# A change to a kernel

A Trainium2 kernel in Tile for eight cores. Each change is traced through the code before it is run; then its result is given, and at the end why.

## The inputs

From the reference program:

~~~python
D_MODEL = 1024
BATCH = 1
SEQ = 256
DEPTH = 2
DEC_BATCH = 1
DEC_SEQ = 2048
PAST_LEN = 256
GRID_W = 64
N_HEADS = 8
N_KV_HEADS = 2
HEAD_DIM = D_MODEL // 16
ATTN_W = N_HEADS * HEAD_DIM
KV_W = N_KV_HEADS * HEAD_DIM
CONV_W = D_MODEL // 4
POOL_W = D_MODEL // 4
POOL_WINDOWS = (2, 4, 8, 16)
POOL_GROUP = POOL_W // len(POOL_WINDOWS)
MIX_W = ATTN_W + CONV_W + POOL_W
SPLIT_SIZES = (ATTN_W, KV_W, KV_W, ATTN_W, CONV_W, CONV_W, CONV_W, CONV_W, POOL_W, POOL_W)
IN_W = sum(SPLIT_SIZES)
SPLIT_IDX = [int(i) for i in np.cumsum(SPLIT_SIZES)[:-1]]
CONV_K = 3
ROPE_THETA = 10000.0
Q_BLOCK = 128
EPS = 1e-6
kernel_name = "hybrid_dit_parallel_heads_step"
_drawn_inputs = setup_float32
def setup_float32(seed: int = 0) -> dict:
    key = jax.random.key(0)
    ks = jax.random.split(key, 20)
    f32 = jnp.float32
    nrm = lambda k, shape, s: jax.random.normal(k, shape, f32) * s
    return {
        "x_prompt": nrm(ks[0], (BATCH, SEQ, D_MODEL), 1.0),
        "x_sample": nrm(ks[1], (DEC_BATCH, DEC_SEQ, D_MODEL), 1.0),
        "cache_k": nrm(ks[2], (DEC_BATCH, DEPTH, PAST_LEN, N_KV_HEADS, HEAD_DIM), 1.0),
        "cache_v": nrm(ks[3], (DEC_BATCH, DEPTH, PAST_LEN, N_KV_HEADS, HEAD_DIM), 1.0),
        "c": nrm(ks[4], (DEC_BATCH, D_MODEL), 1.0),
        "c_ctx": nrm(ks[5], (D_MODEL,), 1.0),
        "norm_g": 1.0 + nrm(ks[6], (DEPTH, D_MODEL), 0.05),
        "w_ada": nrm(ks[7], (DEPTH, D_MODEL, 3 * D_MODEL), 0.5 * D_MODEL ** -0.5),
        "b_ada": nrm(ks[8], (DEPTH, 3 * D_MODEL), 0.02),
        "w_in": nrm(ks[9], (DEPTH, D_MODEL, IN_W), D_MODEL ** -0.5),
        "q_norm_g": 1.0 + nrm(ks[10], (DEPTH, HEAD_DIM), 0.05),
        "k_norm_g": 1.0 + nrm(ks[11], (DEPTH, HEAD_DIM), 0.05),
        "conv_w": nrm(ks[12], (DEPTH, CONV_K, CONV_W), CONV_K ** -0.5),
        "conv_b": nrm(ks[13], (DEPTH, CONV_W), 0.02),
        "pool_w": nrm(ks[14], (DEPTH, len(POOL_WINDOWS), POOL_GROUP, POOL_GROUP), POOL_GROUP ** -0.5),
        "pool_scale": 1.0 + nrm(ks[15], (DEPTH, POOL_W), 0.1),
        "w_out": nrm(ks[16], (DEPTH, MIX_W, D_MODEL), MIX_W ** -0.5),
        "final_g": 1.0 + nrm(ks[17], (D_MODEL,), 0.05),
    }
def setup_float32(seed=0):
    import zlib
    import numpy as np
    out = dict(_drawn_inputs(seed))
    spreads = {}
    factors = {'cache_k': 8.0, 'cache_v': 8.0, 'q_norm_g': 8.0, 'conv_b': 8.0, 'pool_scale': 4.511}
    for name, (base, spread) in spreads.items():
        noise = np.random.default_rng([zlib.crc32(name.encode()), seed]).standard_normal(out[name].shape)
        drawn = base * np.exp(spread * noise) if base else spread * noise
        out[name] = __import__('jax').numpy.asarray(drawn.astype(out[name].dtype))
    for name, factor in factors.items():
        out[name] = (out[name] * factor).astype(out[name].dtype)
    return out
def setup_inputs():
    return {k: jnp.asarray(v).astype(jnp.bfloat16) for k, v in setup_float32(0).items()}
~~~

## The kernel

This version passes the check below.

~~~python
import numpy as np
import ml_dtypes
from concourse import mybir
import concourse.bass as bass
ACT = mybir.ActivationFunctionType
ALU = mybir.AluOpType
AX = mybir.AxisListType
BF = mybir.dt.bfloat16
F32 = mybir.dt.float32
NC = 8
TS, TP = 256, 32
T = TS + TP
SM, PR = slice(TP, T), slice(0, TP)
SWAP = [i + 16 if i < 16 else i - 16 for i in range(32)]
SAFE = 60.0 * 8.0
EPS = 1e-6
GROUPS = [list(range(NC))]
CORES = ("core_a", "core_b", "hbm")
def input_shard_spec():
    return {
        "x_prompt": (None, CORES, None),
        "x_sample": (None, CORES, None),
        "w_ada": (None, None, CORES),
        "b_ada": (None, CORES),
    }
def _const_mats():
    ident = np.eye(128)
    ones = np.ones((128, 128))
    blk = np.kron(np.eye(2), np.ones((64, 64)))
    sel = np.zeros((128, 64))
    for h in range(4):
        for q in range(32):
            sel[h * 32 + q, (h // 2) * 32 + q] = 1.0
    return np.concatenate([ident, ones, blk, sel], axis=1).astype(ml_dtypes.bfloat16)
def _tables():
    n = 2048
    row = np.repeat(np.arange(n // 64), 64).astype(np.float32)
    col = np.tile(np.arange(64), n // 64).astype(np.float32)
    inv = 1.0 / (10000.0 ** (np.arange(0, 32, 2, dtype=np.float32) / 32))
    cs = np.zeros((128, 2, n), np.float32)
    for p in range(128):
        d = p % 64
        ang = (row if d < 32 else col) * inv[d % 16]
        cs[p, 0], cs[p, 1] = np.cos(ang), np.sin(ang) * (-1.0 if d % 32 < 16 else 1.0)
    cs = cs.reshape(128, 2, NC, TS).transpose(2, 0, 1, 3).reshape(NC * 128, 2 * TS)
    ic = np.zeros((NC, 128, 2, T), np.float32)
    for gi, win in enumerate((2, 4, 8, 16)):
        for nn, per, off in ((2048, TS, TP), (256, TP, 0)):
            t = np.arange(nn)
            lo = np.clip(t - win // 2, 0, nn - 1)
            hi = np.clip(t - win // 2 + win - 1, 0, nn - 1)
            iv = (1.0 / (hi - lo + 1)).astype(np.float32)
            for r in range(NC):
                ic[r, (gi % 2) * 64:(gi % 2) * 64 + 64, gi // 2, off:off + per] = iv[r * per:(r + 1) * per]
    return cs, ic.reshape(NC * 128, 2 * T)
def kernel(tc, ins, outs):
    nc = tc.nc
    o_yp, o_ys, o_nk, o_nv = outs
    mats_d = nc.inline_tensor(_const_mats(), name="k_mats")
    cs_np, ic_np = _tables()
    cs_d = nc.inline_tensor(cs_np, name="k_rope")
    ic_d = nc.inline_tensor(ic_np, name="k_icnt")
    def after(inst, dep, sync=False):
        kind = mybir.DependencyClass.Sync if sync else mybir.DependencyClass.NoSync
        tc.add_manual_dep(inst.ins, dep.ins.name, mybir.DependencyInfo(kind, mybir.DependencyReason.DATA),
                          reason="order")
    with (
        tc.sbuf_pool(name="cst", bufs=1) as cst,
        tc.sbuf_pool(name="wts", bufs=1) as wts,
        tc.sbuf_pool(name="lay", bufs=1) as lay,
        tc.sbuf_pool(name="wk", bufs=2) as wk,
        tc.psum_pool(name="pA", bufs=2) as pA,
        tc.psum_pool(name="pM", bufs=2) as pM,
        tc.psum_pool(name="pV", bufs=2) as pV,
    ):
        def psA(shape=(128, 2, 512), dt=F32):
            return pA.tile(list(shape), dt, name="psA", tag="A")
        def psM(shape=(128, 512), dt=F32):
            return pM.tile(list(shape), dt, name="psM", tag="M")
        def psV(shape=(128, 512), dt=F32):
            return pV.tile(list(shape), dt, name="psV", tag="V")
        nc.scalar.preload_act_table_set("natural_log_exp_and_others")
        cc2 = cst.tile([16, 128], BF, name="cc2")
        nc.sync.dma_start(out=cc2[0:8, :], in_=ins["c"].rearrange("o (b p) -> (o b) p", p=128))
        nc.scalar.dma_start(out=cc2[8:16, :], in_=ins["c_ctx"].rearrange("(b p) -> b p", p=128))
        mats = cst.tile([128, 448], BF, name="mats")
        nc.sync.dma_start(out=mats[:], in_=mats_d[:, :])
        wada = [wts.tile([128, 8, 384], BF, name="wada", tag="wada")]
        nc.scalar.dma_start(out=wada[0][:], in_=ins["w_ada"][0].rearrange("(k p) c -> p k c", p=128))
        xs = wts.tile([128, 2, 1024], BF, name="xs", tag="wY")
        nc.sync.dma_start(out=xs[:], in_=ins["x_sample"][0].rearrange("(b p) d -> p b d", p=128))
        xp = wts.tile([32, 1024], BF, name="xp", tag="w_out")
        nc.sync.dma_start(out=xp[:], in_=ins["x_prompt"][0])
        ident, ones, blk1, sel = mats[:, 0:128], mats[:, 128:256], mats[:, 256:384], mats[:, 384:448]
        vr = cst.tile([50, 128], BF, name="vr")
        for r0, n, ap in (
            (16, 6, ins["b_ada"].rearrange("l (b p) -> (l b) p", p=128)),
            (0, 16, ins["norm_g"].rearrange("l (b p) -> (l b) p", p=128)),
            (22, 12, ins["conv_w"].rearrange("l k (b p) -> (l k b) p", p=128)),
            (34, 4, ins["conv_b"].rearrange("l (b p) -> (l b) p", p=128)),
            (38, 4, ins["pool_scale"].rearrange("l (b p) -> (l b) p", p=128)),
            (42, 8, ins["final_g"].rearrange("(b p) -> b p", p=128)),
        ):
            nc.gpsimd.dma_start(out=vr[r0:r0 + n, :], in_=ap)
        vg = cst.tile([4, 64], BF, name="vg")
        nc.gpsimd.dma_start(out=vg[0:2, :], in_=ins["q_norm_g"][:, :])
        nc.gpsimd.dma_start(out=vg[2:4, :], in_=ins["k_norm_g"][:, :])
        pid = nc.partition_id()
        w_in = ins["w_in"]
        w_parts = {"kv": (512, 256), "q": (0, 512), "u": (2304, 256), "hc": (1280, 256), "cc": (1792, 256),
                   "za": (768, 512), "bc": (1536, 256), "zc": (2048, 256), "zp": (2560, 256)}
        w_place = {"u": ("wX", 0), "hc": ("wX", 256), "cc": ("wX", 512), "zp": ("wX", 768),
                   "za": ("wY", 0), "bc": ("wY", 512), "zc": ("wY", 768)}
        def load_w(l, W, big, names, gate=None):
            for nm in names:
                if nm == "out":
                    t = wts.tile([128, 8, 1024], BF, name="w_out", tag="w_out")
                    d = nc.sync.dma_start(out=t[:], in_=ins["w_out"][l].rearrange("(k p) c -> p k c", p=128))
                else:
                    c0, n = w_parts[nm]
                    tag, off = w_place.get(nm, (nm, 0))
                    if tag not in big:
                        size = 1024 if tag in ("wX", "wY") else n
                        big[tag] = wts.tile([128, 8, size], BF, name="w_" + tag, tag=tag)
                    t = big[tag][:, :, off:off + n]
                    d = nc.sync.dma_start(out=t, in_=w_in[l, :, c0:c0 + n].rearrange("(k p) c -> p k c", p=128))
                if gate is not None:
                    after(d, gate, sync=True)
                W[nm] = t
        eps_t = cst.tile([128, 1], F32, name="eps")
        nc.vector.memset(eps_t[:], EPS)
        pv = cst.tile([128, 54], F32, name="pv")
        ps = psM((128, 512), BF)
        nc.tensor.transpose(ps[:, 0:16], cc2[:, :], ident[0:16, 0:16])
        cf = cst.tile([128, 16], F32, name="cf")
        nc.vector.tensor_copy(cf[:], ps[:, 0:16])
        ec = cst.tile([128, 16], F32, name="ec")
        nc.scalar.activation(ec[:], cf[:], ACT.Exp, scale=-1.0)
        s2 = cst.tile([128, 16], F32, name="s2")
        nc.vector.tensor_scalar(ec[:], ec[:], 1.0, None, ALU.add)
        nc.vector.reciprocal(ec[:], ec[:])
        nc.vector.tensor_tensor(s2[:], cf[:], ec[:], ALU.mult)
        csil = cst.tile([128, 8, 2, 2], BF, name="csil")
        s2v = s2[:].rearrange("p (c b) -> p b c", c=2)
        nc.vector.tensor_copy(csil[:, :, 0, :], s2v)
        nc.vector.tensor_tensor(csil[:, :, 1, :], s2v, csil[:, :, 0, :], ALU.subtract)
        cwh = pv[:, 22:42]
        def params():
            ps = psM((128, 512), BF)
            nc.tensor.transpose(ps[:, 0:50], vr[:, :], ident[0:50, 0:50])
            nc.tensor.transpose(ps[0:64, 50:54], vg[:, :], ident[0:4, 0:4])
            nc.vector.tensor_copy(pv[:, 0:50], ps[:, 0:50])
            for hf in range(2):
                nc.vector.tensor_copy(pv[64 * hf:64 * hf + 64, 50:54], ps[0:64, 50:54])
        def modulation(l, first=False):
            ps = psM()
            for j in range(3):
                for k in range(8):
                    nc.tensor.matmul(ps[:, 4 * j:4 * j + 4], lhsT=wada[l][:, k, j * 128:(j + 1) * 128],
                                     rhs=csil[:, k, :, :].rearrange("p h c -> p (h c)"),
                                     start=(k == 0), stop=(k == 7))
            if first:
                params()
            pj = ps[:, 0:12].rearrange("p (j h c) -> p j h c", h=2, c=2)
            ml = cst.tile([128, 3, 2], F32, name=f"ml{l}")
            nc.vector.tensor_tensor(ml[:], pj[:, :, 0, :],
                                    pv[:, 16 + 3 * l:19 + 3 * l].unsqueeze(2).to_broadcast([128, 3, 2]), ALU.add)
            last = nc.vector.tensor_tensor(ml[:], pj[:, :, 1, :], ml[:], ALU.add)
            mod = cst.tile([128, 8, 6], F32, name=f"mod{l}")
            with tc.collective(replica_groups=GROUPS, shared_outs=[mod[:]], sems=1) as cc:
                (recv,) = cc.sems
                inc = cc.remote_dma_broadcast_einops(mod[:], ml[:].rearrange("p j c -> p (j c)"), remote_sem=recv,
                                                     repeat="R p f -> S p R f")
                cc.wait_inc(recv, inc, acquire=[mod[:]])
            m24 = mod[:].rearrange("p r (j c) -> p (r j) c", c=2)
            A = cst.tile([128, 8, 2], F32, name=f"A{l}")
            nc.vector.scalar_tensor_tensor(
                A[:], m24[:, 8:16, :], 1.0,
                pv[:, 8 * l:8 + 8 * l].unsqueeze(2).to_broadcast([128, 8, 2]), ALU.add, ALU.mult)
            return (A, m24[:, 0:8, :], m24[:, 16:24, :]), last
        m0, gate0 = modulation(0, first=True)
        mods = [m0]
        Ws, bigs = [{}, {}], [{}, {}]
        load_w(0, Ws[0], bigs[0], ["kv"])
        xT = cst.tile([128, 8, T], F32, name="xT")
        xps = []
        for hb in range(2):
            ps = psA((128, 4, 512), BF)
            for j in range(4):
                b = 4 * hb + j
                nc.tensor.transpose(ps[:, j, PR], xp[:, b * 128:(b + 1) * 128], ident[0:32, 0:32])
                for tb in range(2):
                    nc.tensor.transpose(ps[:, j, TP + tb * 128:TP + (tb + 1) * 128],
                                        xs[:, tb, b * 128:(b + 1) * 128], ident)
            nc.vector.tensor_copy(xT[:, 4 * hb:4 * hb + 4, :], ps[:, :, 0:T])
            xps.append(ps)
        KT = [[cst.tile([128, 18, 128], BF, name=f"KT{g}_{l}") for g in range(2)] for l in range(2)]
        VA = [cst.tile([128, 18, 2, 65], BF, name=f"VA_{l}") for l in range(2)]
        KP = [cst.tile([128, 8, TP], BF, name=f"KP_{l}") for l in range(2)]
        VP = [cst.tile([128, 8, TP], BF, name=f"VP_{l}") for l in range(2)]
        HG = [cst.tile([128, 10, 72], BF, name=f"HG_{l}") for l in range(2)]
        Q = [cst.tile([128, 4, TS], BF, name=f"Q{g}") for g in range(2)]
        QP = cst.tile([128, 4, TP], BF, name="QP")
        bdw = []
        def cache_loads(l, dep=None):
            kc = wk.tile([128, 2, 128], BF, name="kc")
            nc.gpsimd.memset(VA[l][:, 16:18, :, 64:65], 1.0)
            nc.gpsimd.memset(HG[l][:], 0.0)
            ds = [nc.sync.dma_start(out=kc[:], in_=ins["cache_k"][0, l].rearrange("(b p) g d -> p b (g d)", p=128))]
            for b in range(2):
                ds.append(nc.sync.dma_start(out=VA[l][:, 16 + b, :, 0:64],
                                            in_=ins["cache_v"][0, l, b * 128:(b + 1) * 128]))
            for d in ds:
                if dep is not None:
                    after(d, dep, sync=True)
            return kc
        def cache_tiles(l, kc):
            ps = psM((128, 512), BF)
            for b in range(2):
                nc.tensor.transpose(ps[:, b * 128:(b + 1) * 128], kc[:, b, :], ident)
            for g in range(2):
                for hf in range(2):
                    nc.vector.tensor_copy(KT[l][g][hf * 64:hf * 64 + 64, 16:18, :],
                                          ps[g * 64:g * 64 + 64, 0:256].rearrange("p (b k) -> p b k", b=2))
                nc.gpsimd.memset(KT[l][g][64:65, 16:18, :], -1.0)
        def pool_weights(l, dep):
            t = cst.tile([128, 2, 128], BF, name=f"bdw{l}")
            nc.gpsimd.memset(t[:], 0.0)
            for gi in range(4):
                p0 = (gi % 2) * 64
                after(nc.sync.dma_start(out=t[p0:p0 + 64, gi // 2, p0:p0 + 64], in_=ins["pool_w"][l, gi]), dep,
                      sync=True)
            bdw.append(t)
        kc0 = cache_loads(0)
        cs = cst.tile([128, 2, TS], F32, name="cs")
        nc.sync.dma_start(out=cs[:], in_=cs_d[bass.ds(pid * 128, 128), :].rearrange("p (a t) -> p a t", a=2))
        load_w(0, Ws[0], bigs[0], ["q"], gate0)
        load_w(0, Ws[0], bigs[0], ["u", "hc", "cc", "za"], gate0)
        def score_limit():
            ps = psM((128, 4, 64))
            for r in range(4):
                nc.tensor.matmul(ps[0:1, r, :], lhsT=ident[0:4, r:r + 1], rhs=vg[:, :], start=True, stop=True)
            gm = cst.tile([1, 4], F32, name="gm")
            nc.vector.tensor_reduce(gm[:], ps[0:1], AX.X, ALU.max, apply_absolute_value=True)
            nc.vector.tensor_tensor(lim[:], gm[:, 0:2], gm[:, 2:4], ALU.mult)
            nc.vector.tensor_scalar(lim[:], lim[:], 64.0, -SAFE, ALU.mult, ALU.add)
        lim = cst.tile([1, 2], F32, name="lim")
        def rstd(c0, c1, ps, sq_eng, src=None):
            n = c1 - c0
            for b in range(0, 8, 2):
                sq = wk.tile([128, 2, T], BF, name="sq")
                xv = xT[:, b:b + 2, c0:c1] if src is None else src[b // 4][:, b % 4:b % 4 + 2, c0:c1]
                if sq_eng is nc.scalar:
                    nc.scalar.activation(sq[:, :, 0:n], xv, ACT.Square)
                else:
                    sq_eng.tensor_tensor(sq[:, :, 0:n], xv, xv, ALU.mult)
                for j in range(2):
                    nc.tensor.matmul(ps[:, 0:n], lhsT=ones, rhs=sq[:, j, 0:n], start=(b + j == 0), stop=(b + j == 7))
            rs = wk.tile([128, T], F32, name="rs", bufs=1)
            nc.scalar.activation(rs[:, 0:n], ps[:, 0:n], ACT.Ln, scale=1.0 / 1024, bias=eps_t[:])
            nc.scalar.activation(rs[:, 0:n], rs[:, 0:n], ACT.Exp, scale=-0.5)
            return rs
        def silu(out, z, n, on_act):
            e = wk.tile([128, T], F32, name="esl")
            nc.scalar.activation(e[:, 0:n], z, ACT.Exp, scale=-1.0)
            if on_act:
                nc.scalar.activation(e[:, 0:n], e[:, 0:n], ACT.Ln, bias=1.0)
                nc.scalar.activation(e[:, 0:n], e[:, 0:n], ACT.Exp, scale=-1.0)
            else:
                nc.gpsimd.tensor_scalar(e[:, 0:n], e[:, 0:n], 1.0, None, ALU.add)
                nc.vector.reciprocal(e[:, 0:n], e[:, 0:n])
            nc.vector.tensor_tensor(out, z, e[:, 0:n], ALU.mult)
        CH = ((0, TP + 128), (TP + 128, T))
        class Layer:
            pass
        def make_layer(l):
            L = Layer()
            W = Ws[l]
            A, SH, GT = mods[l]
            st = {}
            def tiles():
                st["xn"] = lay.tile([128, 8, T], BF, name="xn")
                st["xlo"] = lay.tile([128, 8, TS], BF, name="xlo")
                st["mall"] = lay.tile([128, 2, 2, 4], BF, name="mall")
                st["VL"] = lay.tile([128, 2, 2, 65], BF, name="VL")
                st["KPl"] = lay.tile([128, 64], BF, name="KPl")
                nc.gpsimd.memset(st["VL"][:, :, :, 64:65], 1.0)
                st["KD"] = [[lay.tile([128, 128], BF, name=f"KD{g}{qb}") for g in range(2)] for qb in range(2)]
            def modulate(qb, rs, r0, xn_eng):
                xn = st["xn"]
                c0 = TP + qb * 128
                xm = wk.tile([128, 8, 128], F32, name="xm")
                for b in range(8):
                    nc.vector.scalar_tensor_tensor(xm[:, b], xT[:, b, c0:c0 + 128], A[:, b, 0:1],
                                                   rs[:, c0 - r0:c0 - r0 + 128], ALU.mult, ALU.mult)
                    if xn_eng is nc.scalar:
                        nc.scalar.activation(xn[:, b, c0:c0 + 128], xm[:, b], ACT.Identity, bias=SH[:, b, 0:1])
                    else:
                        xn_eng.tensor_scalar(xn[:, b, c0:c0 + 128], xm[:, b], SH[:, b, 0:1], None, ALU.add)
                return xm
            def low_part(qb, xm):
                c0 = TP + qb * 128
                for b in range(8):
                    nc.vector.scalar_tensor_tensor(st["xlo"][:, b, qb * 128:qb * 128 + 128], xm[:, b], SH[:, b, 0:1],
                                                   st["xn"][:, b, c0:c0 + 128], ALU.add, ALU.subtract)
            def modulate_prompt(rs):
                xq = wk.tile([128, 8, TP], F32, name="xq", bufs=1)
                G = nc.gpsimd
                G.tensor_tensor(xq[:], xT[:, :, PR], rs[:, PR].unsqueeze(1).to_broadcast([128, 8, TP]), ALU.mult)
                G.tensor_tensor(xq[:], xq[:], A[:, :, 1:2].to_broadcast([128, 8, TP]), ALU.mult)
                G.tensor_tensor(st["xn"][:, :, PR], xq[:], SH[:, :, 1:2].to_broadcast([128, 8, TP]), ALU.add)
            def group_mm(out, lhs, rhs, first, start, stop):
                i = nc.tensor.matmul(out, lhsT=lhs, rhs=rhs, start=start, stop=stop, skip_group_check=True)
                if first is not None:
                    after(i, first)
                return i
            def headnorm(src, ss, n, gcol):
                sq = wk.tile([128, 512], BF, name="hsq")
                nc.scalar.activation(sq[:, 0:n], src, ACT.Square)
                nc.tensor.matmul(ss, lhsT=blk1, rhs=sq[:, 0:n], start=True, stop=True)
                hr = wk.tile([128, 512], F32, name="hr")
                nc.scalar.activation(hr[:, 0:n], ss, ACT.Ln, scale=1.0 / 64, bias=eps_t[:])
                nc.scalar.activation(hr[:, 0:n], hr[:, 0:n], ACT.Exp, scale=-0.5)
                st["last_hn"] = nc.vector.scalar_tensor_tensor(hr[:, 0:n], src, gcol, hr[:, 0:n], ALU.mult, ALU.mult)
                return hr
            def rope(hn, m, qb):
                n = m * 128
                cv = cs[:, 0:1, qb * 128:(qb + 1) * 128].to_broadcast([128, m, 128])
                sv = cs[:, 1:2, qb * 128:(qb + 1) * 128].to_broadcast([128, m, 128])
                sh = wk.tile([128, 4, 128], F32, name="sh", bufs=1)
                nc.vector.stream_shuffle(sh[:, 0:m, :].rearrange("p m t -> p (m t)"), hn[:, 0:n], SWAP)
                t1 = wk.tile([128, 4, 128], F32, name="t1")
                nc.gpsimd.tensor_tensor(t1[:, 0:m, :], hn[:, 0:n].rearrange("p (m t) -> p m t", m=m), cv, ALU.mult)
                nc.vector.tensor_tensor(sh[:, 0:m, :], sh[:, 0:m, :], sv, ALU.mult)
                nc.vector.tensor_tensor(t1[:, 0:m, :], t1[:, 0:m, :], sh[:, 0:m, :], ALU.add)
                return t1
            gk, gq = pv[:, 52 + l:53 + l], pv[:, 50 + l:51 + l]
            def kv(qb, bank):
                xn, VL, KD = st["xn"], st["VL"], st["KD"][qb]
                s0 = TP + qb * 128
                pk, pvv = bank(), bank()
                for k in range(8):
                    nc.tensor.matmul(pk[:, 0:128], lhsT=W["kv"][:, k, 0:128], rhs=xn[:, k, s0:s0 + 128],
                                     start=(k == 0), stop=(k == 7))
                for k in range(8):
                    nc.tensor.matmul(pvv[:, 0:128], lhsT=xn[:, k, s0:s0 + 128], rhs=W["kv"][:, k, 128:256],
                                     start=(k == 0), stop=(k == 7))
                nc.vector.tensor_copy(VL[:, qb, :, 0:64], pvv[:, 0:128].rearrange("p (g d) -> p g d", g=2))
                hn = headnorm(pk[:, 0:128], pk[:, 128:256], 128, gk)
                t1 = rope(hn, 1, qb)
                for g in range(2):
                    nc.scalar.copy(KD[g][64:128, :], t1[g * 64:g * 64 + 64, 0, :])
                    last = nc.vector.tensor_copy(KD[g][0:64, :], t1[g * 64:g * 64 + 64, 0, :])
                    nc.gpsimd.memset(KD[g][64:65, :], -1.0)
                return last
            def kv_prompt(bank):
                xn, KPl = st["xn"], st["KPl"]
                pk, pvp = bank(), bank()
                for k in range(8):
                    nc.tensor.matmul(pk[:, 0:TP], lhsT=W["kv"][:, k, 0:128], rhs=xn[:, k, PR],
                                     start=(k == 0), stop=(k == 7))
                for k in range(8):
                    nc.tensor.matmul(pvp[:, 0:TP], lhsT=W["kv"][:, k, 128:256], rhs=xn[:, k, PR],
                                     start=(k == 0), stop=(k == 7))
                nc.vector.tensor_copy(KPl[:, 32:64], pvp[:, 0:TP])
                hn = headnorm(pk[:, 0:TP], pk[:, 128:128 + TP], TP, gk)
                nc.vector.tensor_copy(KPl[:, 0:32], hn[:, 0:TP])
            def send(pairs):
                dsts = [d for d, _ in pairs]
                with tc.collective(replica_groups=GROUPS, shared_outs=dsts, sems=1) as cc:
                    (recv,) = cc.sems
                    inc = 0
                    for d, s in pairs:
                        inc += cc.remote_dma_broadcast_einops(d, s, remote_sem=recv, repeat="R p f -> S p R f")
                    cc.wait_inc(recv, inc, acquire=dsts)
            def exchange(halves):
                pairs = []
                for qb in halves:
                    r8 = slice(8 * qb, 8 * qb + 8)
                    for g in range(2):
                        pairs.append((KT[l][g][:, r8, :], st["KD"][qb][g][:]))
                    pairs.append((VA[l][:, r8, :, :].rearrange("p r g e -> p r (g e)"),
                                  st["VL"][:, qb].rearrange("p g e -> p (g e)")))
                send(pairs)
            def query(qb, bank):
                xn, xlo = st["xn"], st["xlo"]
                q0 = qb * 128
                pq, ss = bank(), bank()
                first = None
                for s in range(4):
                    for k in range(8):
                        i = group_mm(pq[:, s * 128:(s + 1) * 128], W["q"][:, k, s * 128:(s + 1) * 128],
                                     xn[:, k, TP + q0:TP + q0 + 128], first, first is None, False)
                        first = first or i
                    for k in range(8):
                        group_mm(pq[:, s * 128:(s + 1) * 128], W["q"][:, k, s * 128:(s + 1) * 128],
                                 xlo[:, k, q0:q0 + 128], first, False, k == 7)
                hn = headnorm(pq[:], ss[:], 512, gq)
                st["hn_inst"] = st["last_hn"]
                t1 = rope(hn, 4, qb)
                for g in range(2):
                    for par in range(2):
                        f = slice(64 * par, 64 * par + 64)
                        hi, lo = Q[g][0:64, par::2, q0:q0 + 128], Q[g][64:128, par::2, q0:q0 + 128]
                        nc.scalar.copy(hi, t1[f, 2 * g:2 * g + 2, :])
                        nc.vector.tensor_tensor(lo, t1[f, 2 * g:2 * g + 2, :], hi, ALU.subtract)
            def query_prompt(bank):
                xn = st["xn"]
                pq = bank()
                for s in range(4):
                    for k in range(8):
                        nc.tensor.matmul(pq[:, s * TP:(s + 1) * TP], lhsT=W["q"][:, k, s * 128:(s + 1) * 128],
                                         rhs=xn[:, k, PR], start=(k == 0), stop=(k == 7))
                hn = headnorm(pq[:, 0:128], pq[:, 128:256], 128, gq)
                hv = hn[:, 0:128].rearrange("p (s t) -> p s t", s=4)
                for g in range(2):
                    for par in range(2):
                        nc.gpsimd.tensor_copy(QP[64 * g:64 * g + 64, par::2, :],
                                              hv[64 * par:64 * par + 64, 2 * g:2 * g + 2, :])
            def set_max(qb, g, mb, bank):
                mr = bank()
                for h in range(4):
                    nc.tensor.matmul(mr[64:65, h * 128:(h + 1) * 128], lhsT=mb[:, h:h + 1], rhs=ident,
                                     start=True, stop=True)
                nc.vector.tensor_copy(Q[g][64:65, :, qb * 128:(qb + 1) * 128],
                                      mr[64:65, :].rearrange("p (h q) -> p h q", h=4))
            def cache_max(qb, bank):
                mall = st["mall"]
                for g in range(2):
                    for hp in range(2):
                        sp = bank()
                        for h in range(2):
                            nc.tensor.matmul(sp[:, h * 256:h * 256 + 256],
                                             lhsT=Q[g][0:64, 2 * hp + h, qb * 128:(qb + 1) * 128],
                                             rhs=KT[l][g][0:64, 16:18, :].rearrange("p b k -> p (b k)"),
                                             start=True, stop=True)
                        nc.vector.tensor_reduce(mall[:, qb, g, 2 * hp:2 * hp + 2],
                                                sp[:].rearrange("p (b k) -> p b k", b=2), AX.X, ALU.max)
                for g in range(2):
                    set_max(qb, g, mall[:, qb, g, :], bank)
            def check(bank):
                mn = lay.tile([128, 1], BF, name="mn")
                nc.vector.tensor_reduce(mn[:], st["mall"][:].rearrange("p a g h -> p (a g h)"), AX.X, ALU.min)
                pf = bank()
                nc.tensor.matmul(pf[0:1, 0:128], lhsT=mn[:], rhs=ident, start=True, stop=True)
                mf = lay.tile([1, 1], F32, name="mf")
                nc.vector.tensor_reduce(mf[:], pf[0:1, 0:128], AX.X, ALU.min)
                flag = lay.tile([1, 1], mybir.dt.int32, name="flag")
                nc.vector.tensor_tensor(flag[:], mf[:], lim[:, l:l + 1], ALU.is_lt)
                st["flag"] = flag
            def fallback():
                fv = nc.values_load(st["flag"][:], min_val=0, max_val=1)
                with tc.If(fv > 0):
                    for qb in range(2):
                        for g in range(2):
                            mp = wk.tile([128, 4, 3], F32, name="mp", bufs=1)
                            for h in range(4):
                                for ci, (b0, n) in enumerate(((0, 8), (8, 8), (16, 2))):
                                    sp = psA()
                                    for s in range((n + 3) // 4):
                                        m = min(4, n - 4 * s)
                                        nc.tensor.matmul(
                                            sp[:, s, 0:m * 128], lhsT=Q[g][0:64, h, qb * 128:(qb + 1) * 128],
                                            rhs=KT[l][g][0:64, b0 + 4 * s:b0 + 4 * s + m, :].rearrange(
                                                "p b k -> p (b k)"), start=True, stop=True)
                                    nc.vector.tensor_reduce(mp[:, h, ci:ci + 1], sp[:] if n == 8 else sp[:, 0, 0:256],
                                                            AX.XY if n == 8 else AX.X, ALU.max)
                            mb = wk.tile([128, 4], BF, name="mb", bufs=1)
                            nc.vector.tensor_reduce(mb[:], mp[:], AX.X, ALU.max)
                            set_max(qb, g, mb, psM)
            def proj(out, w, b, c0, c1):
                xn = st["xn"]
                for k in range(8):
                    nc.tensor.matmul(out, lhsT=W[w][:, k, b * 128:(b + 1) * 128], rhs=xn[:, k, c0:c1],
                                     start=(k == 0), stop=(k == 7))
            def halo_tiles():
                st["ue"] = lay.tile([128, 2, 320], BF, name="ue")
                st["ce"] = lay.tile([128, 2, 292], BF, name="ce")
                st["hsb"] = lay.tile([128, 2, T], BF, name="hsb")
            def uhc(c0, c1):
                ue, ce, hsb = st["ue"], st["ce"], st["hsb"]
                s0 = max(c0, TP)
                for b in range(2):
                    pu = psM()
                    proj(pu[:, 0:c1 - c0], "u", b, c0, c1)
                    nc.scalar.copy(ue[:, b, 8 + s0 - TP:8 + c1 - TP], pu[:, s0 - c0:c1 - c0])
                    if c0 == 0:
                        nc.scalar.copy(ue[:, b, 280:312], pu[:, PR])
                for b in range(2):
                    ph = psM()
                    proj(ph[:, 0:c1 - c0], "hc", b, c0, c1)
                    nc.scalar.copy(hsb[:, b, c0:c1], ph[:, 0:c1 - c0])
                    pc = psM()
                    proj(pc[:, 0:c1 - c0], "cc", b, c0, c1)
                    nc.vector.tensor_tensor(ce[:, b, 1 + s0 - TP:1 + c1 - TP], pc[:, s0 - c0:c1 - c0],
                                            hsb[:, b, s0:c1], ALU.mult)
                    if c0 == 0:
                        nc.vector.tensor_tensor(ce[:, b, 259:291], pc[:, PR], hsb[:, b, PR], ALU.mult)
            def halos():
                ue, ce = st["ue"], st["ce"]
                HL = lay.tile([128, 4, 18], BF, name="HL")
                for kind, (uc, cc_) in enumerate(((8, 1), (256, 256), (280, 259), (304, 290))):
                    nc.gpsimd.tensor_copy(HL[:, kind, 0:16].rearrange("p (b e) -> p b e", b=2), ue[:, :, uc:uc + 8])
                    nc.gpsimd.tensor_copy(HL[:, kind, 16:18].rearrange("p (b e) -> p b e", b=2),
                                          ce[:, :, cc_:cc_ + 1])
                send([(HG[l][:, 1:9, :], HL[:].rearrange("p k e -> p (k e)")),
                      (KP[l][:], st["KPl"][:, 0:32]), (VP[l][:], st["KPl"][:, 32:64])])
            def gate_tile(w, nb):
                st["s" + w] = lay.tile([128, nb, T], BF, name="s" + w)
            def gate(w, nb, c0, c1):
                for b in range(nb):
                    pz = psM()
                    proj(pz[:, 0:c1 - c0], w, b, c0, c1)
                    silu(st["s" + w][:, b, c0:c1], pz[:, 0:c1 - c0], c1 - c0, w == "za")
            def mix_tile():
                st["mix"] = lay.tile([128, 8, T], BF, name="mix")
            def unit(qb, g):
                mix = st["mix"]
                qs = slice(qb * 128, (qb + 1) * 128)
                ms = slice(TP + qb * 128, TP + (qb + 1) * 128)
                po = psV((128, 4, 65))
                first = None
                order = [16, 17] + list(range(16))
                for jp in range(9):
                    s_ps = psA()
                    js = order[2 * jp:2 * jp + 2]
                    for s, j in enumerate(js):
                        nc.tensor.matmul(s_ps[:, s, :], lhsT=KT[l][g][:, j, :], rhs=Q[g][:, :, qs],
                                         start=True, stop=True)
                    pt = wk.tile([128, 2, 512], BF, name="pt", bufs=4)
                    nc.scalar.activation(pt[:], s_ps[:], ACT.Exp, scale=0.125)
                    for s, j in enumerate(js):
                        for h in range(4):
                            i = group_mm(po[:, h, :], pt[:, s, h * 128:(h + 1) * 128], VA[l][:, j, g, :], first,
                                         first is None, jp == 8 and s == 1)
                            first = first or i
                rl = wk.tile([128, 4], F32, name="rl")
                nc.vector.reciprocal(rl[:], po[:, :, 64])
                on = wk.tile([128, 4, 64], BF, name="on")
                nc.vector.tensor_tensor(on[:], po[:, :, 0:64], rl[:].unsqueeze(2).to_broadcast([128, 4, 64]),
                                        ALU.mult)
                ot = psV((128, 2, 128), BF)
                for b in range(2):
                    nc.tensor.transpose(ot[:, b, :], on[:, 2 * b:2 * b + 2, :].rearrange("p h d -> p (h d)"), ident)
                nc.vector.tensor_tensor(mix[:, 2 * g:2 * g + 2, ms], ot[:], st["sza"][:, 2 * g:2 * g + 2, ms], ALU.mult)
            def conv():
                ue, ce, mix, szc = st["ue"], st["ce"], st["mix"], st["szc"]
                for slot, kind, ucol, ccol in ((0, 1, 0, 0), (2, 0, 264, 257), (0, 3, 272, 258), (2, 2, 312, 291)):
                    srcv = HG[l][:, bass.ds(pid + slot, 1), kind * 18:(kind + 1) * 18]
                    nc.vector.tensor_copy(ue[:, :, ucol:ucol + 8],
                                          srcv[:, 0, 0:16].rearrange("p (b e) -> p b e", b=2))
                    nc.vector.tensor_copy(ce[:, :, ccol:ccol + 1],
                                          srcv[:, 0, 16:18].rearrange("p (b e) -> p b e", b=2))
                cv = lay.tile([128, 2, 290], BF, name="cv")
                for b in range(2):
                    w = [cwh[:, l * 6 + k * 2 + b:l * 6 + k * 2 + b + 1] for k in range(3)]
                    cb = cwh[:, 12 + l * 2 + b:13 + l * 2 + b]
                    nc.vector.tensor_scalar(cv[:, b, :], ce[:, b, 1:291], w[1], cb, ALU.mult, ALU.add)
                    nc.vector.scalar_tensor_tensor(cv[:, b, :], ce[:, b, 0:290], w[0], cv[:, b, :], ALU.mult, ALU.add)
                    nc.vector.scalar_tensor_tensor(cv[:, b, :], ce[:, b, 2:292], w[2], cv[:, b, :], ALU.mult, ALU.add)
                    pb = psM()
                    proj(pb[:, 0:T], "bc", b, 0, T)
                    for lo, hi, clo in ((TP, T, 0), (0, TP, 258)):
                        tb_ = wk.tile([128, TS], BF, name="cvb")
                        n = hi - lo
                        nc.vector.tensor_tensor(tb_[:, 0:n], pb[:, lo:hi], cv[:, b, clo:clo + n], ALU.mult)
                        nc.gpsimd.tensor_tensor(mix[:, 4 + b, lo:hi], tb_[:, 0:n], szc[:, b, lo:hi], ALU.mult)
            def pool():
                ue, mix, szp = st["ue"], st["mix"], st["szp"]
                dd = lay.tile([128, 2, T], BF, name="dd")
                sA = lay.tile([128, 2, 320], F32, name="sA")
                sB = lay.tile([128, 2, 320], F32, name="sB")
                G = nc.gpsimd
                G.tensor_tensor(sA[:, :, 0:319], ue[:, :, 0:319], ue[:, :, 1:320], ALU.add)
                G.tensor_tensor(sB[:, :, 0:317], sA[:, :, 0:317], sA[:, :, 2:319], ALU.add)
                wsum = lay.tile([128, 2, T], F32, name="wsum")
                def put(p0, b, src, half):
                    for lo, n, c0 in ((TP, TS, 8), (0, TP, 280)):
                        G.tensor_tensor(wsum[p0:p0 + 64, b, lo:lo + n], src[p0:p0 + 64, b, c0 - half:c0 - half + n],
                                        ic[p0:p0 + 64, b, lo:lo + n], ALU.mult)
                put(0, 0, sA, 1)
                put(64, 0, sB, 2)
                G.tensor_tensor(sA[:, 1, 0:313], sB[:, 1, 0:313], sB[:, 1, 4:317], ALU.add)
                put(0, 1, sA, 4)
                G.tensor_tensor(sB[:, 1, 0:305], sA[:, 1, 0:305], sA[:, 1, 8:313], ALU.add)
                put(64, 1, sB, 8)
                for lo, n, c0 in ((TP, TS, 8), (0, TP, 280)):
                    G.tensor_tensor(dd[:, :, lo:lo + n], wsum[:, :, lo:lo + n], ue[:, :, c0:c0 + n], ALU.subtract)
                for b in range(2):
                    pp = psM()
                    nc.tensor.matmul(pp[:, 0:T], lhsT=bdw[l][:, b, :], rhs=dd[:, b, :], start=True, stop=True)
                    nc.vector.scalar_tensor_tensor(mix[:, 6 + b, :], pp[:, 0:T],
                                                   cwh[:, 16 + l * 2 + b:17 + l * 2 + b], szp[:, b, :],
                                                   ALU.mult, ALU.mult)
            def prompt():
                mix, sza = st["mix"], st["sza"]
                kvps = psM((128, 4, 128), BF)
                for a in range(2):
                    for b in range(2):
                        nc.tensor.transpose(kvps[:, 2 * a + b, :],
                                            (KP, VP)[a][l][:, 4 * b:4 * b + 4, :].rearrange("p r q -> p (r q)"), ident)
                kvt = lay.tile([128, 4, 128], BF, name="kvt")
                nc.vector.tensor_copy(kvt[:], kvps[:])
                nc.sync.dma_start(out=o_nk[0, l].rearrange("(b p) g d -> p b (g d)", p=128), in_=kvt[:, 0:2, :])
                nc.sync.dma_start(out=o_nv[0, l].rearrange("(b p) g d -> p b (g d)", p=128), in_=kvt[:, 2:4, :])
                for g in range(2):
                    r = slice(64 * g, 64 * g + 64)
                    sp = psM((128, 256))
                    nc.tensor.matmul(sp[:], lhsT=QP[r, :, :].rearrange("p h q -> p (h q)"), rhs=KP[l][r, :, :],
                                     start=True, stop=True)
                    nm = wk.tile([128, 1], F32, name="nm")
                    nc.vector.tensor_reduce(nm[:], sp[:], AX.X, ALU.max)
                    nc.vector.tensor_scalar(nm[:], nm[:], -0.125, None, ALU.mult)
                    pp_ = wk.tile([128, 256], BF, name="ppr")
                    lsum = wk.tile([128, 1], F32, name="lsum")
                    nc.scalar.activation(pp_[:], sp[:], ACT.Exp, scale=0.125, bias=nm[:], accum_out=lsum[:])
                    tp = psM((128, 2, 128), BF)
                    for b in range(2):
                        nc.tensor.transpose(tp[:, b, :], pp_[:, b * 128:(b + 1) * 128], ident)
                    pts = wk.tile([128, 2, 128], BF, name="pts")
                    nc.vector.tensor_copy(pts[:], tp[:])
                    op = psM((128, 64))
                    for b in range(2):
                        nc.tensor.matmul(op[:], lhsT=pts[:, b, :], rhs=kvt[:, 2 + b, g * 64:(g + 1) * 64],
                                         start=(b == 0), stop=(b == 1))
                    rl = wk.tile([128, 1], F32, name="rlp")
                    nc.vector.reciprocal(rl[:], lsum[:])
                    o2 = wk.tile([128, 128], BF, name="o2")
                    nc.gpsimd.memset(o2[:], 0.0)
                    for h in range(4):
                        nc.vector.tensor_scalar(o2[h * 32:(h + 1) * 32, (h % 2) * 64:(h % 2) * 64 + 64],
                                                op[h * 32:(h + 1) * 32, :], rl[h * 32:(h + 1) * 32, :], None,
                                                ALU.mult)
                    oc = psM((128, 64))
                    nc.tensor.matmul(oc[:], lhsT=o2[:], rhs=sel, start=True, stop=True)
                    nc.vector.tensor_tensor(mix[:, 2 * g:2 * g + 2, PR], oc[:].rearrange("p (b q) -> p b q", b=2),
                                            sza[:, 2 * g:2 * g + 2, PR], ALU.mult)
            def outproj_a():
                mix = st["mix"]
                c0, c1 = CH[0]
                for b in range(8):
                    py = psM()
                    for k in range(8):
                        nc.tensor.matmul(py[:, c0:c1], lhsT=W["out"][:, k, b * 128:(b + 1) * 128],
                                         rhs=mix[:, k, c0:c1], start=(k == 0), stop=(k == 7))
                    nc.vector.scalar_tensor_tensor(xT[:, b, TP:c1], py[:, TP:c1], GT[:, b, 0:1], xT[:, b, TP:c1],
                                                   ALU.mult, ALU.add)
                    nc.vector.scalar_tensor_tensor(xT[:, b, PR], py[:, PR], GT[:, b, 1:2], xT[:, b, PR],
                                                   ALU.mult, ALU.add)
            def outproj_b(banks):
                mix = st["mix"]
                c0, c1 = CH[1]
                firsts = [None, None]
                ks = (0, 1, 4, 5, 6, 7, 2, 3)
                for part in (ks[:6], ks[6:]):
                    for b in range(8):
                        for k in part:
                            o = banks[b // 4][:, (b % 4) * 128:(b % 4) * 128 + 128]
                            i = group_mm(o, W["out"][:, k, b * 128:(b + 1) * 128], mix[:, k, c0:c1], firsts[b // 4],
                                         firsts[b // 4] is None, k == 3)
                            firsts[b // 4] = firsts[b // 4] or i
                for b in range(8):
                    nc.vector.scalar_tensor_tensor(xT[:, b, c0:c1], banks[b // 4][:, (b % 4) * 128:(b % 4) * 128 + 128],
                                                   GT[:, b, 0:1], xT[:, b, c0:c1], ALU.mult, ALU.add)
            for k_, f in list(locals().items()):
                if callable(f) or k_ == "st":
                    setattr(L, k_, f)
            return L
        def final(tb, bank, sq_eng):
            c0, c1 = CH[tb]
            s0 = max(c0, TP)
            rs = rstd(c0, c1, bank(), sq_eng)
            yT = lay.tile([128, 8, 128], BF, name="yT", tag="xn")
            yTp = lay.tile([128, 8, TP], BF, name="yTp")
            for b in range(8):
                nc.vector.scalar_tensor_tensor(yT[:, b, :], xT[:, b, s0:c1], pv[:, 42 + b:43 + b],
                                               rs[:, s0 - c0:c1 - c0], ALU.mult, ALU.mult)
                if tb == 0:
                    nc.vector.scalar_tensor_tensor(yTp[:, b, :], xT[:, b, PR], pv[:, 42 + b:43 + b], rs[:, PR],
                                                   ALU.mult, ALU.mult)
            ps = bank((128, 8, 128), BF)
            for b in range(8):
                nc.tensor.transpose(ps[:, b, :], yT[:, b, :], ident)
            yt = lay.tile([128, 1280 if tb == 0 else 1024], BF, name=f"yt{tb}", tag=("sA", "sB")[tb])
            nc.vector.tensor_copy(yt[:, 0:1024], ps[:].rearrange("p b c -> p (b c)"))
            yg = wts.tile([128, 8, 1024], BF, name=f"yg{tb}", tag=("wX", "wY")[tb])
            dsts, srcs = [yg[:]], [yt[:, 0:1024]]
            if tb == 0:
                ps2 = bank((128, 2, 128), BF)
                for hb in range(2):
                    nc.tensor.transpose(ps2[:, hb, :], yTp[:, 4 * hb:4 * hb + 4, :].rearrange("p b t -> p (b t)"),
                                        ident)
                nc.vector.tensor_copy(yt[:, 1024:1280], ps2[:].rearrange("p b c -> p (b c)"))
                ygp = lay.tile([128, 8, 256], BF, name="ygp", tag="xlo")
                dsts.append(ygp[:])
                srcs.append(yt[:, 1024:1280])
            with tc.collective(replica_groups=GROUPS, shared_outs=dsts, sems=1) as cc:
                (recv,) = cc.sems
                inc = 0
                for d, s in zip(dsts, srcs):
                    inc += cc.remote_dma_broadcast_einops(d, s, remote_sem=recv, repeat="R p f -> S p R f")
                cc.wait_inc(recv, inc, acquire=dsts)
            nc.sync.dma_start(out=o_ys[0].rearrange("(r b p) d -> b p r d", r=8, b=2)[tb], in_=yg[:])
            if tb == 0:
                dst = o_yp[0].rearrange("(r t) (hb b c) -> b t r hb c", r=8, hb=2, b=4)
                for b in range(4):
                    for hb in range(2):
                        nc.sync.dma_start(out=dst[b][:, :, hb, :],
                                          in_=ygp[b * 32:(b + 1) * 32, :, hb * 128:(hb + 1) * 128])
        def two(t):
            it = iter((t[:, 0, :], t[:, 1, :]))
            return lambda: next(it)
        def bankA():
            return psA()[:, 0, :]
        L0 = make_layer(0)
        L0.tiles()
        rs0 = rstd(0, T, psV(), nc.scalar, xps)
        xmA = L0.modulate(0, rs0, 0, nc.scalar)
        L0.kv(0, psV)
        xmB = L0.modulate(1, rs0, 0, nc.scalar)
        L0.kv(1, psV)
        L0.exchange((0, 1))
        L0.low_part(0, xmA)
        L0.low_part(1, xmB)
        cache_tiles(0, kc0)
        L0.query(0, two(psA()))
        gq0 = L0.st["hn_inst"]
        L0.query(1, two(psA()))
        L0.cache_max(0, bankA)
        L0.cache_max(1, bankA)
        score_limit()
        L0.check(psV)
        load_w(0, Ws[0], bigs[0], ["zc", "bc", "zp"], gq0)
        def gated(out, in_, dep):
            after(nc.sync.dma_start(out=out, in_=in_), dep, sync=True)
        ic = cst.tile([128, 2, T], F32, name="ic")
        gated(ic[:], ic_d[bass.ds(pid * 128, 128), :].rearrange("p (a t) -> p a t", a=2), gq0)
        pool_weights(0, gq0)
        wada.append(wts.tile([128, 8, 384], BF, name="wada", tag="wada"))
        gated(wada[1][:], ins["w_ada"][1].rearrange("(k p) c -> p k c", p=128), gq0)
        load_w(0, Ws[0], bigs[0], ["out"], gq0)
        kc1 = cache_loads(1, gq0)
        pool_weights(1, gq0)
        L0.modulate_prompt(rs0)
        L0.kv_prompt(psM)
        L0.halo_tiles()
        L0.uhc(0, T)
        L0.halos()
        L0.gate_tile("za", 4)
        L0.gate("za", 4, 0, T)
        L0.query_prompt(psM)
        def branches(L):
            L.gate_tile("zc", 2)
            L.gate_tile("zp", 2)
            L.gate("zc", 2, 0, T)
            L.conv()
            L.gate("zp", 2, 0, T)
            L.pool()
        L0.mix_tile()
        branches(L0)
        m1, _ = modulation(1)
        mods.append(m1)
        cache_tiles(1, kc1)
        L0.fallback()
        load_w(1, Ws[1], bigs[1], ["kv", "q", "u", "hc", "cc", "za", "bc", "zc", "zp"])
        L1 = make_layer(1)
        L0.unit(0, 0)
        L0.unit(0, 1)
        L0.prompt()
        L0.unit(1, 0)
        L0.unit(1, 1)
        L0.outproj_a()
        L1.tiles()
        rs1 = rstd(*CH[0], psM(), nc.gpsimd)
        xmA = L1.modulate(0, rs1, 0, nc.gpsimd)
        L1.kv(0, psM)
        L1.exchange((0,))
        L1.low_part(0, xmA)
        L1.query(0, psM)
        L1.cache_max(0, psM)
        L1.modulate_prompt(rs1)
        L1.kv_prompt(psM)
        ob = psA()
        L0.outproj_b((ob[:, 0, :], ob[:, 1, :]))
        rs2 = rstd(*CH[1], psV(), nc.scalar)
        xmB = L1.modulate(1, rs2, CH[1][0], nc.scalar)
        L1.kv(1, psV)
        L1.exchange((1,))
        L1.low_part(1, xmB)
        L1.query(1, two(psA()))
        gq1 = L1.st["hn_inst"]
        L1.cache_max(1, bankA)
        L1.check(psV)
        load_w(1, Ws[1], bigs[1], ["out"], gq1)
        L1.halo_tiles()
        L1.gate_tile("za", 4)
        L1.uhc(*CH[0])
        L1.gate("za", 4, *CH[0])
        L1.uhc(*CH[1])
        L1.halos()
        L1.gate("za", 4, *CH[1])
        L1.query_prompt(psM)
        L1.fallback()
        L1.mix_tile()
        L1.unit(0, 0)
        L1.unit(0, 1)
        branches(L1)
        L1.prompt()
        L1.unit(1, 0)
        L1.unit(1, 1)
        L1.outproj_a()
        final(0, psM, nc.gpsimd)
        ob = psA()
        L1.outproj_b((ob[:, 0, :], ob[:, 1, :]))
        final(1, psV, nc.scalar)
~~~

## The check

Each version is built for the chip and then run in the instruction-level simulator with its race detector on. The run must end, and the outputs must be finite and agree with the reference within bounds. A version can fail by a data race, a semaphore race, a deadlock, NaN or inf, wrong values, a read of memory that it has not written, or a refusal by the build. The simulator fills memory that was never written with NaN and refuses most reads of bytes that still belong to an earlier tile. Tile gives a tile its slot at its first write; tiles of one tag take their slots in the order in which the code first writes them, while other ready work may be reordered; a deadlock over slots is found when the kernel is built.

## Change 1, to the kernel above

~~~diff
--- before.py
+++ after.py
@@ -514,7 +514,7 @@
                     silu(st["s" + w][:, b, c0:c1], pz[:, 0:c1 - c0], c1 - c0, w == "za")
             def mix_tile():
                 st["mix"] = lay.tile([128, 8, T], BF, name="mix")
-            def unit(qb, g):
+            def unit(qb, g, between=None):
                 mix = st["mix"]
                 qs = slice(qb * 128, (qb + 1) * 128)
                 ms = slice(TP + qb * 128, TP + (qb + 1) * 128)
@@ -534,6 +534,8 @@
                             i = group_mm(po[:, h, :], pt[:, s, h * 128:(h + 1) * 128], VA[l][:, j, g, :], first,
                                          first is None, jp == 8 and s == 1)
                             first = first or i
+                if between is not None:
+                    between()
                 rl = wk.tile([128, 4], F32, name="rl")
                 nc.vector.reciprocal(rl[:], po[:, :, 64])
                 on = wk.tile([128, 4, 64], BF, name="on")
@@ -746,9 +748,11 @@
         L0.halo_tiles()
         L0.uhc(0, T)
         L0.halos()
-        L0.gate_tile("za", 4)
-        L0.gate("za", 4, 0, T)
         L0.query_prompt(psM)
+        L0.fallback()
+        def gate_a(L):
+            L.gate_tile("za", 4)
+            L.gate("za", 4, 0, T)
         def branches(L):
             L.gate_tile("zc", 2)
             L.gate_tile("zp", 2)
@@ -756,17 +760,16 @@
             L.conv()
             L.gate("zp", 2, 0, T)
             L.pool()
+        load_w(1, Ws[1], bigs[1], ["kv", "q", "u", "hc", "cc", "za", "bc", "zc", "zp"])
         L0.mix_tile()
+        L0.unit(0, 0, lambda: gate_a(L0))
+        L0.unit(0, 1)
         branches(L0)
+        L0.prompt()
         m1, _ = modulation(1)
         mods.append(m1)
         cache_tiles(1, kc1)
-        L0.fallback()
-        load_w(1, Ws[1], bigs[1], ["kv", "q", "u", "hc", "cc", "za", "bc", "zc", "zp"])
         L1 = make_layer(1)
-        L0.unit(0, 0)
-        L0.unit(0, 1)
-        L0.prompt()
         L0.unit(1, 0)
         L0.unit(1, 1)
         L0.outproj_a()
@@ -793,16 +796,13 @@
         L1.check(psV)
         load_w(1, Ws[1], bigs[1], ["out"], gq1)
         L1.halo_tiles()
-        L1.gate_tile("za", 4)
         L1.uhc(*CH[0])
-        L1.gate("za", 4, *CH[0])
         L1.uhc(*CH[1])
         L1.halos()
-        L1.gate("za", 4, *CH[1])
         L1.query_prompt(psM)
         L1.fallback()
         L1.mix_tile()
-        L1.unit(0, 0)
+        L1.unit(0, 0, lambda: gate_a(L1))
         L1.unit(0, 1)
         branches(L1)
         L1.prompt()
~~~

### Trace

1. The diff, in order.
 - `unit(qb, g, between=None)`: new argument.
 - Inside `unit`: `between()` runs after the nine `jp` trips and before `rl`. `po` (tag V) stays live across it.
 - Layer 0: `gate_tile`/`gate("za")` leave their place after `halos`. `fallback()` moves up to just after `query_prompt`. `gate_a` is new (tag M, tiles `sza` and `esl`, weights in tag `wY`).
 - Layer 0: `load_w(1, ...)` (tags kv, q, wX, wY) now precedes `unit(0,0)`, gate_a and `branches(L0)`. `prompt` follows `branches`. `modulation(1)` and `cache_tiles(1)` come after those.
 - Layer 1: the two chunked `za` gates are removed. `gate_a(L1)` runs inside `unit(0, 0)` over 0..T.

2. `unit`, the held bank. Could `po` with a live `between` exhaust tag V? Pool pV has 2 slots of one bank. In `unit(0,0)` `po` takes slot 0. gate_a allocates only `pz = psM()`. Then `ot = psV(...)` takes slot 1, and `po` is released after `on` is written. The next unit's `po` is written after `ot` in tag order, so it takes slot 0. gate_a needs no V slot, so no circle can form here. pA (2 banks x 2 slots), pM (2) and pV (2) total 8 banks, unchanged.

3. gate_a's operands. `st["sza"]` is created by `gate_tile("za", 4)` as [128,4,288] BF, under the same name as before. Who reads it first? `mix[:, 2*g:2*g+2, ms]` multiplied by `st["sza"]` at the end of `unit(0,0)`, after `between()`. Trips b=0,1,2,3 write `sza[:, b, 0:288]`: each runs 8 matmuls into `pz[:, 0:288]` (1152 bytes, within one bank), then Exp, Ln, Exp on `esl` and a VectorE multiply. That VectorE instruction has one PSUM input (z) and one SBUF input (e), which is legal. `unit(0,1)` reads blocks 2 and 3, and `prompt` reads columns 0:32 of all four; both are later. The write precedes the read under that name on every path.

4. `between` when absent: `L0.unit(0, 1)`, `unit(1, *)` and layer 1's other calls pass nothing, and `if between is not None` skips it. `gate_a` and `branches` are defined before their calls, and the lambda takes L0 or L1 explicitly. `setattr` in `make_layer` exports `gate_tile`, `gate` and `unit`.

5. `fallback` moved earlier. It reads `st["flag"]` from `check`, which is far earlier, together with KT[0] from `exchange` and `cache_tiles(0)`, and Q from `query`. It writes `Q[g][64:65, ...]` through `set_max`. The first `unit` follows it in the code, so the corrected maximum is read. Does the block need slots that outer work holds for ever? It takes `sp = psA()` and `psM`. The earlier psA tiles (queries, `bankA`) have their readers before it, as do the M tiles of `query_prompt`. `mp` and `mb` are its own tags. Nothing inside waits on later code.

6. The moved `load_w(1, ...)`, worked by tag.
 - "kv": old readers are `L0.kv` and `kv_prompt`, all earlier in the code.
 - "q": old readers are `query` and `query_prompt`, earlier.
 - "wX" is [128,8,1024], one slot. Old parts u, hc and cc are read by `uhc`, earlier; zp is read by `gate("zp")` in `branches(L0)`, now later in the code than the new tile's DMA.
 - "wY": old parts za (gate_a), bc (`conv`) and zc (`gate("zc")`) are all read after the new tile's DMA in code order.
 Two questions follow.

7. First: can the old reads see layer 1's weights? `big` is `bigs[1]`, an empty dictionary, so `tag not in big` creates a separate tile. `W[nm] = t` sets Ws[1], while L0's `W = Ws[l]` still names the layer 0 views. The one slot passes to the new tile at its first write, and the old tile's release depends on every accessor, including za, bc, zc and zp. The new DMAs therefore wait for those matmuls to complete; neither a race nor a read of another tile's bytes results.

8. Second: does an old reader wait on a new write, closing a circle? First blocked trip: DMA "u" into wX#2 waits for the last zp matmul (b=1, k=7). That matmul needs `xn` of layer 0, wX#1 (loaded under gate `gq0`, before the fallback) and an M slot. M order from here: four za tiles, two zc, two bc, two zp, two in `pool`, then `prompt` and `modulation(1)`. Each is drained by ScalarE or VectorE work on layer 0 data only. Middle: "za" into wY#2 waits for the bc matmuls in `conv`, which need `xn` of layer 0, the layer 0 bc weights and an M slot. Last: zc and zp of layer 1 fill further slices of the same tiles. No layer 0 reader touches Ws[1].

9. The queue view: if "u" stands on the SP queue with its wait, what sits behind it that branches need? `ic`, both `pool_weights`, wada[1], kc1 and the zc/bc/zp loads were all issued earlier. Behind it are `prompt`'s `o_nk`/`o_nv` stores, which only hold `kvt`, next written in layer 1. TensorE work is not behind SP there. The Trainium skill's overview states that engines run separate streams synchronised by semaphores, so a waiting SP does not stop TensorE. No circle.

10. `prompt` after `branches`: KP[0] and VP[0] come from `halos`, QP from `query_prompt`, and `sza` from gate_a. `mix` columns PR, blocks 0..3, are written only here; conv and pool write blocks 4..7. `outproj_a` follows. L1's `query_prompt` rewrites QP after these reads.

11. `modulation(1)` after the first units: wada[1], csil and pv are ready, `params` is not repeated, and `mods.append(m1)` still precedes `make_layer(1)`, which reads `mods[l]`. KT[1] blocks 16:18 are still written before `L1.cache_max`. Around `modulation(1)` the collective order is the same on all eight cores: exchange, halos, modulation(1), exchange.

12. Layer 1: `sza`#2 is first written in gate_a(L1), after L0's last reader, `unit(1,1)`. gate_a(L1) reads `xn` over 0:288, complete after `modulate(1, ...)` and `modulate_prompt`. wY#2's za is read before `final` writes yg1 under "wY". The chunks 0..160 and 160..288 merge into one range of the same values.

13. Forecast: no fault was found. The riskiest new access is layer 1's DMA into wX/wY, written in the code before layer 0's za/bc/zc/zp reads. It is closed by the separate tile from `if tag not in big` and a release that waits for all accessors, none of which depends on the new load. A small doubt stays about how the scheduler carries that long wait.

Verdict before the run: it passes the check (chance of passing: 83 in 100).

### Result

The version passed the check.

## Why change 1 passed

A near version read memory that it had not written, or went out of bounds:

~~~text
concourse.bass_interp.WorkerFailure: Worker process crashed during simulation: 1 (exit code 1), 2 (exit code 1), 3 (exit code 1), 4 (exit code 1), 6 (exit code 1), 7 (exit code 1), 8 (exit code 1)
Worker 1 raised RuntimeError: Attempt to read data for sbuf tensor sza_1109 (id: 109) accessed memory that's uninitialized
(The other workers' errors are in this exception's `raised`, and on stderr.)
~~~

From that version to this one:

~~~diff
--- before.py
+++ after.py
@@ -515,5 +515,5 @@
             def mix_tile():
                 st["mix"] = lay.tile([128, 8, T], BF, name="mix")
-            def unit(qb, g):
+            def unit(qb, g, between=None):
                 mix = st["mix"]
                 qs = slice(qb * 128, (qb + 1) * 128)
@@ -535,4 +535,6 @@
                                          first is None, jp == 8 and s == 1)
                             first = first or i
+                if between is not None:
+                    between()
                 rl = wk.tile([128, 4], F32, name="rl")
                 nc.vector.reciprocal(rl[:], po[:, :, 64])
@@ -749,6 +751,8 @@
         L0.query_prompt(psM)
         L0.fallback()
+        def gate_a(L):
+            L.gate_tile("za", 4)
+            L.gate("za", 4, 0, T)
         def branches(L):
-            L.gate("za", 4, 0, T)
             L.gate_tile("zc", 2)
             L.gate_tile("zp", 2)
@@ -759,6 +763,5 @@
         load_w(1, Ws[1], bigs[1], ["kv", "q", "u", "hc", "cc", "za", "bc", "zc", "zp"])
         L0.mix_tile()
-        L0.gate_tile("za", 4)
-        L0.unit(0, 0)
+        L0.unit(0, 0, lambda: gate_a(L0))
         L0.unit(0, 1)
         branches(L0)
@@ -800,6 +803,5 @@
         L1.fallback()
         L1.mix_tile()
-        L1.gate_tile("za", 4)
-        L1.unit(0, 0)
+        L1.unit(0, 0, lambda: gate_a(L1))
         L1.unit(0, 1)
         branches(L1)
~~~

The rule comes from the check and the message: a VectorE multiply that reads bytes never written is refused, so the bytes of `sza` that a reader reads must be written by a line that stands in the code before that reader. Each `unit` ends by reading `st["sza"][:, 2 * g:2 * g + 2, ms]`. In this version `unit(0, 0)` runs `between()` before that read; `gate_a` calls `L.gate_tile("za", 4)` and `L.gate("za", 4, 0, T)`, and its four trips write `sza[:, b, 0:288]`. `unit(0, 1)`, `prompt` and `unit(1, *)` read later.

The near version called `L0.gate_tile("za", 4)` before `L0.unit(0, 0)`, but left the writing `L.gate("za", 4, 0, T)` inside `branches`, behind both `unit(0, 0)` and `unit(0, 1)`. The tile existed and nothing had filled it, which matches the message "sza_1109 ... accessed memory that's uninitialized". The likely read is the multiply in `L0.unit(0, 0)`; the message names no instruction. Layer 1 had the same order.

In the kernel before the change, `L0.gate("za", 4, 0, T)` stood ahead of every unit, and layer 1's two chunked gates stood ahead of its units.

The early `load_w(1, ...)` is harmless: `if tag not in big` makes a new tile, which takes the slot only when the old za, bc, zc and zp readers are done, and none of them needs the new load.

On a chip. No chip run of this version is shown, and a pass in the simulator leaves that open.

The trace in hindsight. The forecast was right. Step 3 decided it: it asks who reads `sza` first and finds gate_a's four trips ahead of that multiply. Steps 6 to 8 close the moved load. A sentence in step 8 is false: the M tiles, a list ending in `modulation(1)`, are "drained by ScalarE or VectorE work on layer 0 data only". The `modulation(1)` tile is added to `pv[:, 16 + 3 * l:19 + 3 * l]`, columns 19 to 21 for l=1, which is layer 1's `b_ada`, after matmuls with `wada[1]`. Those inputs are loaded earlier, so no circle follows. Two smaller slips change no conclusion. Step 3 says that `mix` is multiplied by `sza`, but `mix` is the output there and `ot` is the other factor. Step 8 says that wX#1 is loaded under `gq0`, but only its zp slice is; u, hc and cc are loaded under `gate0`. The pass settles the closing doubt about how the scheduler carries the long wait of the wX/wY loads in this build. No step rests on left-out lines.

To carry over. When a producer is moved past or into a consumer, find the line that writes the tile, not the one that calls `tile()`, and check that it precedes the first read in code order in every layer.
